# A change to a kernel

A Trainium2 kernel in raw Bass. Each change is traced through the code before it is run; then its result is given, and at the end why.

## The inputs

From the reference program:

~~~python
D_MODEL = 2048
BATCH = 1
SEQ = 256
DEPTH = 2
N_MIXERS = 2
PLE_DIM = 256
D_FF = ((8 * D_MODEL // 3 + 255) // 256) * 256
EPS = 1e-6
GM_WIDTH = D_MODEL
GM_CHUNK = 128
GM_HEAD_DIM = 128
GM_HEADS = GM_WIDTH // GM_HEAD_DIM
S5_WIDTH = D_MODEL
S5_GROUP = 16
S5_GROUPS = S5_WIDTH // S5_GROUP
S5_STATE = 64
DT_MIN = 1e-3
DT_MAX = 1e-1
N_A = (DEPTH + 1) // 2
N_B = DEPTH // 2
kernel_name = "hybrid_gmlp_s5_interleaved_trunk"
~~~

The reference program's inputs, by name, type and shape:

~~~text
x: float32 [1, 256, 2048]
p: float32 [2, 1, 256, 256]
norm_mix: float32 [2, 2048]
norm_ffn: float32 [2, 2048]
norm_ple: float32 [2, 2048]
norm_final: float32 [2048]
gm_w_in: float32 [1, 2048, 4096]
gm_ln_g: float32 [1, 2048]
gm_ln_b: float32 [1, 2048]
gm_w_s: float32 [1, 16, 128, 128]
gm_b_s: float32 [1, 16, 128]
gm_w_out: float32 [1, 2048, 2048]
s5_w_in: float32 [1, 2048, 2048]
s5_a_re: float32 [1, 128, 64]
s5_a_im: float32 [1, 128, 64]
s5_log_dt: float32 [1, 128]
s5_b_re: float32 [1, 128, 64, 16]
s5_b_im: float32 [1, 128, 64, 16]
s5_c_re: float32 [1, 128, 16, 64]
s5_c_im: float32 [1, 128, 16, 64]
s5_d: float32 [1, 2048]
s5_w_out: float32 [1, 2048, 4096]
ffn_w1: float32 [2, 2048, 5632]
ffn_w3: float32 [2, 2048, 5632]
ffn_w2: float32 [2, 5632, 2048]
ple_w_gate: float32 [2, 2048, 2048]
ple_w_proj: float32 [2, 256, 2048]
~~~

## The kernel

This version passes the check below. Parts that the changes do not touch are left out, as marked.

~~~python
import math
from contextlib import ExitStack
import concourse.bass as bass
from concourse import mybir
F32 = mybir.dt.float32
F32R = mybir.dt.float32r
I32 = mybir.dt.int32
ACT = mybir.ActivationFunctionType
ALU = mybir.AluOpType
AX = mybir.AxisListType
P = 128
TOK = 256
D = 2048
KB = D // P
DFF = 5632
NW = 512
QB = NW // P
NT = D // NW
TK = 2
# ... lines 20 to 25 left out
CH = 16
ST = 64
T = 8
NC = TOK // T
PAIRS = GROUPS // 2
QP = 4
GB = 8
DUOS = KB // 2
DP = 2 * QP
STAGES = [("v", NT, 8), ("us", NT, 8), ("out0", NT, 8),
          ("up0a", 2 * FA, 8), ("dn0a", NT, 2 * FA), ("up0b", 2 * FB, 8), ("dn0b", NT, 2 * FB), ("gate0", NT, 9),
# ... lines 37 to 44 stand in the diff
        if name == "out1":
            order += [(name, n, j) for n, j in EARLY]
            order += [(name, n, j) for n in range(3, cols) for j in range(depth)]
        else:
            order += [(name, n, j) for n in range(cols) for j in range(depth)]
    return order
ORDER = plan()
TILES = len(ORDER)
INDEX = {key: t for t, key in enumerate(ORDER)}
DEPTH_OF = {name: depth for name, _, depth in STAGES}
def start(stage, n=0):
# ... lines 56 to 62 left out
COLUMNS = sorted(((end(s, n), s, n) for s, cols, _ in STAGES for n in range(cols)))
ACT_COUNT, Z_COUNT, X_COUNT = {}, {}, {}
for _, s_, n_ in COLUMNS:
    if not taken_by_dve(s_, n_):
        ACT_COUNT[s_, n_] = len(ACT_COUNT) + 1
    if s_ in ("us", "gate0", "gate1") or odd_up(s_, n_) or (s_ == "out1" and n_ % 2):
        Z_COUNT[s_, n_] = len(Z_COUNT) + 1
    if s_ in ("out0", "gate0", "gate1") or s_[:2] == "dn" or (s_ == "out1" and n_ % 2):
        X_COUNT[s_, n_] = len(X_COUNT) + 1
BANKS, OWNER = {}, {}
# ... lines 73 to 79 stand in the diff
            OWNER[c_] = (s_, n_)
TURN_OF = {key: c for c, key in OWNER.items()}
QUADS = [("x", n, n, 4 * n, 0, None, 4 + 2 * (n % 2)) for n in range(NT)]
def quads(stage, cols, block, row, after, per=1):
    for i, n in enumerate(cols):
        QUADS.append((stage, n, i, block + 4 * i, row, end(stage, n) + after, 4))
quads("us", range(NT), 16, None, 1)
quads("out0", range(NT), 0, 2, 1)
quads("up0a", range(1, 2 * FA, 2), 16, None, 1)
quads("up0b", range(1, 2 * FB, 2), 16, None, 1)
quads("dn0b", range(NT), 0, 4, 1)
quads("gate0", range(NT), 24, 1, 2)
quads("out1", range(1, 2 * NT, 2), 24, 3, 2)
quads("up1a", range(1, 2 * FA, 2), 0, None, 1)
quads("up1b", range(1, 2 * FB, 2), 0, None, 1)
quads("dn1b", range(NT), 24, 5, 1)
FIRST_Q = {}
# ... lines 97 to 104 stand in the diff
RMS = {"v": 0, "us": 0, "up0a": 1, "up0b": 1, "gate0": 2, "win": 3, "up1a": 4, "up1b": 4, "gate1": 5}
BUILD_A = [start("up0a", 2 * b) + 9 for b in range(FA)] + [start("dn0a", n) + 5 for n in range(NT)]
BUILD_A += [start("up0b", 2 * b) + 9 for b in range(FB)] + [start("dn0b") + 5]
BUILD_B = [t + 3 for t in BUILD_A]
CT_AT = [start("out0") + 12 + 4 * r for r in range(4)]
MIX_AT = [start("us", n) + 6 for n in range(NT)]
SET_AT = start("v", 1)
WT_AT = [start("v", 2) + 2, start("v", 2) + 6]
# ... lines 113 to 120 stand in the diff
class Chain:
    def __init__(self, eng, sem):
        self.eng, self.sem, self.n = eng, sem, 0
    def __call__(self, ins):
        ins.then_inc(self.sem, 1)
        self.n += 1
        self.eng.wait_ge(self.sem, self.n)
def trunk(nc, x, p, norm_mix, norm_ffn, norm_ple, norm_final, gm_w_in, gm_ln_g, gm_ln_b, gm_w_s, gm_b_s,
          gm_w_out, s5_w_in, s5_a_re, s5_a_im, s5_log_dt, s5_b_re, s5_b_im, s5_c_re, s5_c_im, s5_d,
          s5_w_out, ffn_w1, ffn_w3, ffn_w2, ple_w_gate, ple_w_proj, out):
    ctx = ExitStack()
    with ctx:
        def sem(name):
            return ctx.enter_context(nc.semaphore(name))
        KBYTE = 1024
        ARENA = 207 * KBYTE
# ... lines 137 to 139 left out
        def place(name, shape, dt=F32, at=None):
            size = 4
            for s in shape[1:]:
                size *= s
            if at is None:
                at = top[0]
                top[0] += (size + 31) // 32 * 32
                assert top[0] <= base + ARENA, name
            return nc.alloc_sbuf_tensor_at(name, shape, dt, offset=at)
        X = place("X", [P, 2, D])
        op_at = top[0]
        OP = place("OP", [P, 40, 2 * TOK], F32R)
        RAW = place("RAW", [P, RING, TK * NW])
        WHI = place("WHI", [P, RING, TK * NW], F32R)
        WLO = place("WLO", [P, RING, TK * NW], F32R)
        s_at = top[0]
        S = place("S", [P, 2, NW])
        Z = place("Z", [P, 2, NW])
        pt_at = top[0]
        PT = place("PT", [P, 2, 2 * TOK], F32R)
        IDENT = place("IDENT", [P, P])
        VEC = place("VEC", [P, 8, KB])
        RC = place("RC", [P, 7, 2])
        ROOT = place("ROOT", [P, 2])
        MS = place("MS", [P, 2])
        MSQ = place("MSQ", [P, 2])
        RHO = place("RHO", [P, PAIRS])
        STAT = place("STAT", [P, 2, 4 * 6])
        MV = place("MV", [P, 2, 2])
        LNR = place("LNR", [P, 2, 1])
        EPSB = place("EPSB", [P, 1])
        BSC = place("BSC", [P, HEADS])
        MASKC = place("MASKC", [P, CH])
        HALF = place("HALF", [P, 2])
        f_at = top[0]
        top[0] += 48 * KBYTE + 512
        assert top[0] <= base + ARENA, top[0] - base
        def f_view(name, shape, off, dt=F32):
# ... lines 178 to 180 left out
            assert off * KBYTE + size <= 48 * KBYTE + 512, name
            return place(name, shape, dt, at=f_at + int(off * KBYTE))
        def op_view(name, shape, off, dt=F32):
            return place(name, shape, dt, at=op_at + int(off * KBYTE))
# ... lines 185 to 194 left out
        LAMA = f_view("LAMA", [P, 2, PAIRS, T], 24)
        LAMD = f_view("LAMD", [P, 2, PAIRS, T], 28)
        PW = f_view("PW", [P, 18, PAIRS], 32)
        LP = f_view("LP", [P, 2, T + 1, PAIRS], 36.5)
# ... lines 199 to 203 left out
        ROT = op_view("ROT", [P, 2, PAIRS, NC], 64)
        CN = f_view("CN", [P, 2, KB, ST], 0)
        CT = f_view("CT", [P, 2, PAIRS, CH], 8)
        RA = f_view("RA", [P, 2, PAIRS // 2, NC // 2], 32)
        RB = f_view("RB", [P, 2, PAIRS // 2, NC // 2], 36)
        ROTP = f_view("ROTP", [P, 5, 2, PAIRS], 42)
        QT = f_view("QT", [P, QP, 2, CH, T], 16)
        DT = f_view("DT", [P, QP, 2, CH, T], 20)
        QS = f_view("QS", [P, QP, 2, P], 32)
        EXP = f_view("EXP", [P, T, CH, T], 36)
        TA = f_view("TA", [P, QP, CH, T], 40)
        TB = f_view("TB", [P, QP, CH, T], 42)
        BBAR = f_view("BBAR", [P, 2, QP, CH], 44)
        BB = f_view("BB", [P, 2, QP, 2 * CH], 44.5)
        DG = f_view("DG", [P, CH, T], 45.5)
        BRAW = f_view("BRAW", [P, 2, QP, CH], 46)
        TQ = [f_view(f"TQ{i}", [P, 2, QP, 2, P], 8 * i) for i in range(2)]
        TD = [f_view(f"TD{i}", [P, 2, QP, 2, P], 16 + 8 * i) for i in range(2)] + [op_view("TD2", [P, 2, QP, 2, P], 8)]
        TKK = [f_view(f"TK{i}", [P, 2, GB, P], 32 + 8 * i) for i in range(2)] + [op_view("TK2", [P, 2, GB, P], 16)]
        TE = [op_view(f"TE{i}", [P, 2, DP, NC], 32 + 2 * i) for i in range(2)]
        CA = op_view("CA", [P, 2, DP * NC], 36)
        CB = op_view("CB", [P, 2, DP * NC], 38)
        CV = op_view("CV", [P, 2, DP * NC], 40)
        SD = [op_view(f"SD{i}", [P, 2, DP, NC], 42 + 2 * i) for i in range(2)]
# ... lines 228 to 235 stand in the diff
        PS = ctx.enter_context(nc.psum_tensor("PS", [P, 8, NW], F32))
        tabq = nc.dram_tensor("tabq", (KB, P, QP * 2 * P), F32).ap()
        tabd = nc.dram_tensor("tabd", (KB, P, QP * 2 * P), F32).ap()
        tabk = nc.dram_tensor("tabk", (KB, P, T * P), F32).ap()
        tabe = nc.dram_tensor("tabe", (2, P, PAIRS * NC), F32).ap()
        ud = nc.dram_tensor("ud", (NT, QB, P, T * NC), F32).ap()
        yd = nc.dram_tensor("yd", (DUOS, 2 * GB, CH, T, NC), F32).ap()
        raw_in = [sem(f"raw_in{s}") for s in range(RING)]
        hi_ready = sem("hi_ready")
        lo_ready = sem("lo_ready")
        split_used = sem("split_used")
        act_took = sem("act_took")
# ... lines 248 to 251 left out
        operand_ready = sem("operand_ready")
# ... lines 253 to 296 left out
        exp_ready = sem("exp_ready")
        q_out = sem("q_out")
        d_out = sem("d_out")
        k_out = sem("k_out")
        tq_in = [sem(f"tq_in{i}") for i in range(2)]
        te_in = [sem(f"te_in{i}") for i in range(2)]
        td_in = [sem(f"td_in{i}") for i in range(3)]
        core_ready = sem("core_ready")
        rt_ready = sem("rt_ready")
# ... lines 306 to 320 stand in the diff
        xg_ready = sem("xg_ready")
        on_v = sem("on_v")
        on_s = sem("on_s")
        out_done = sem("out_done")
        block = ctx.enter_context(nc.Block())
        def acc(stage, n):
            b = BANKS[stage, n]
            return PS[:, b:b + 2, :]
        def weight_of(stage, n, j):
# ... lines 330 to 349 left out
        def _(sp):
# ... lines 351 to 375 left out
            for ri, cw in enumerate((s5_c_re, s5_c_im)):
                sp.dma_start(CN[:, ri, :, :], cw[0].rearrange("(b g) c s -> (g c) b s", g=GB)).then_inc(c_in, 16)
            def load_b(b):
                if b:
                    sp.wait_ge(b_used, b)
                for ri, bw in enumerate((s5_b_re, s5_b_im)):
                    sp.dma_start(BRAW[:, ri, :, :], bw[0].rearrange("(q g) s c -> (g s) q c", g=2)[:, QP * b:QP * b + QP, :]
# ... lines 383 to 385 left out
            for i in range(4):
# ... lines 387 to 389 left out
                ri, half = i // 2, i % 2
                size = PAIRS // 2 * NC
                sp.dma_start(tabe[ri, :, size * half:size * half + size],
                             ROT[:, ri, PAIRS // 2 * half:PAIRS // 2 * (half + 1), :].rearrange("p q k -> p (q k)")
# ... lines 394 to 412 left out
            def load_te(d):
                if d >= 2:
                    sp.wait_ge(sd_ready, d - 1)
                sp.dma_start(TE[d % 2][:, :, :, :].rearrange("p r q k -> p r (q k)"),
                             tabe.rearrange("r p n -> p r n")[:, :, DP * NC * d:DP * NC * (d + 1)]).then_inc(te_in[d % 2], 16)
            def load_td(d):
                if set_before(d) is not None:
                    sp.wait_ge(out_of, set_before(d) + 1)
                sp.dma_start(TD[DSET[d]][:, :, :, :, :].rearrange("p b q r n -> p b (q r n)"), duo(tabd, d)).then_inc(td_in[DSET[d]], 16)
            def load_tk(d):
                sp.dma_start(TKK[DSET[d]][:, :, :, :].rearrange("p b g n -> p (b g) n"),
                             tabk[2 * d:2 * d + 2].rearrange("b (g c) (j n) -> (c j) (b g) n", g=GB, j=T)).then_inc(td_in[DSET[d]], 16)
# ... lines 425 to 439 left out
            load_tq(1)
            loads_to(g0 + 23)
            load_te(1)
            loads_to(g0 + 26)
            load_td(1)
            loads_to(g0 + 29)
            load_tk(1)
            loads_to(W0 + 9)
            sp.wait_ge(split_used, W0)
# ... lines 449 to 480 stand in the diff
                    if g == INTO_AT[d - 2] - W0 + 12 + d % 2:
                        load_te(d)
                for d in range(3, DUOS):
                    if g == OUT_AT[set_before(d)] - W0 + 9:
# ... lines 485 to 495 stand in the diff
            sp.dma_start(GF[:, :], norm_final.unsqueeze(0).to_broadcast([P, D])).then_inc(g_in, 16)
            loads_to(TILES)
            rows = lambda th: out[0, P * th:P * th + P, :]
            sp.wait_ge(on_v, 1)
            sp.dma_start(rows(0)[:, 0:3 * NW], ON[:, 0, 0:3 * NW]).then_inc(out_done, 16)
            sp.wait_ge(on_s, 1)
            sp.dma_start(rows(1)[:, 0:3 * NW], ON[:, 1, 0:3 * NW]).then_inc(out_done, 16)
            sp.wait_ge(on_v, 2)
            sp.dma_start(out[0].rearrange("(h p) d -> p h d", p=P)[:, :, 3 * NW:], ON[:, :, 3 * NW:]).then_inc(out_done, 16)
            sp.wait_ge(out_done, 16 * 3)
        @block.gpsimd
        def _(pool):
# ... lines 508 to 533 left out
            for j in range(1, T):
                G_.tensor_copy(LAMA[:, :, :, j], LP[:, :, j, :])
            for j in range(T - 1):
                G_.tensor_copy(LAMD[:, :, :, j], LP[:, :, T - j, :])
            step(G_.tensor_copy(LAMD[:, :, :, T - 1], LP[:, :, 1, :]))
# ... lines 539 to 550 left out
            for m in range(5):
                n = 1 << m
                for h in range(2):
                    pairs = slice(size * h, size * h + size)
                    old = ROT[:, :, pairs, 0:n]
                    turn = lambda ri: ROTP[:, m, ri, pairs].unsqueeze(1).unsqueeze(3).to_broadcast([P, 2, size, n])
# ... lines 557 to 563 left out
            small = lambda i: TA[:, i, :, :].rearrange("p c j -> p (c j)")[:, 0:QP * CH].rearrange("p (q c) -> p q c", q=QP)
            shape = [P, QP, CH, T]
            for b in range(KB):
                pairs = slice(QP * b, QP * b + QP)
                fac = lambda ri: FAC[:, ri, pairs].unsqueeze(2).to_broadcast([P, QP, CH])
# ... lines 569 to 576 left out
                bbar = lambda ri: BBAR[:, ri, :, :].unsqueeze(3).to_broadcast(shape)
                down = lambda ri: LAMD[:, ri, pairs, :].unsqueeze(2).to_broadcast(shape)
# ... lines 579 to 592 left out
                G_.tensor_tensor(BB[:, :, :, :].rearrange("p r q (g c) -> p (r q) g c", g=2),
                                 BBAR[:, :, :, :].rearrange("p r q c -> p (r q) c").unsqueeze(2).to_broadcast([P, 2 * QP, 2, CH]),
                                 HALF[:, :].unsqueeze(1).unsqueeze(3).to_broadcast([P, 2 * QP, 2, CH]), ALU.mult)
# ... lines 596 to 598 left out
                c = lambda ri: CT[:, ri, pairs, :].unsqueeze(3).to_broadcast(shape)
                up = lambda ri: LAMA[:, ri, pairs, :].unsqueeze(2).to_broadcast(shape)
# ... lines 601 to 607 left out
            def decay(d):
                G_.tensor_copy(RT[d % 2][:, :, 1:NC],
                               RHO[:, DP * d:DP * d + DP].unsqueeze(2).to_broadcast([P, DP, NC - 1])).then_inc(rt_ready, 1)
            pool.wait_ge(split_used, end("dn0b", NT - 1))
            for i in range(2):
                G_.memset(RT[i][:, :, 0:1], 0.0)
                last = G_.memset(SD[i][:, :, :, 0:1], 0.0)
            last.then_inc(core_ready, 1)
            for d in range(DUOS):
# ... lines 617 to 625 left out
        def _(act):
            A_ = nc.scalar
            done = [0]
            def section():
# ... lines 630 to 636 left out
                A_.activation(WHI[:, t % RING, :], RAW[:, t % RING, :], ACT.Copy).then_inc(hi_ready, 1)
# ... lines 638 to 640 left out
            def high(q):
                _, n, _, block_, row, _, bank = QUADS[q]
                for h in range(2):
                    act.wait_ge(turned, 2 * q + h + 1)
                    if row is None:
                        A_.activation(OP[:, block_ + 2 * h:block_ + 2 * h + 2, 0:TOK],
                                      PS[:, bank + h, :].rearrange("p (k t) -> p k t", t=TOK), ACT.Copy).then_inc(operand_hi, 1)
                    else:
                        for m in range(2):
                            k = 4 * QUADS[q][2] + 2 * h + m
                            last = A_.activation(OP[:, block_ + 2 * h + m, 0:TOK], PS[:, bank + h, TOK * m:TOK * m + TOK],
                                                 ACT.Identity, scale=VEC[:, row, k:k + 1])
                        last.then_inc(operand_hi, 1)
            def quad_of(stage, n, hook):
                q = FIRST_Q[stage] + n
                until(QUADS[q][5] + 1)
                high(q)
            def take(stage, n, dst, func, scaled=True):
# ... lines 659 to 661 left out
                for th in range(2):
                    if scaled:
                        last = A_.activation(dst(th), acc(stage, n)[:, th, :], func, scale=RC[:, RMS[stage], th:th + 1])
                    else:
                        last = A_.activation(dst(th), acc(stage, n)[:, th, :], func)
                last.then_inc(act_took, 1)
            in_s = lambda th: S[:, th, :]
            in_z = lambda th: Z[:, th, :]
            def root(i):
                act.wait_ge(ms_ready, i + 1)
                A_.activation(ROOT[:, :], MS[:, :], ACT.Sqrt, bias=EPSB[:, 0:1]).then_inc(root_ready, 1)
# ... lines 673 to 678 left out
            A_.activation(VEC[:, :, :].rearrange("p v k -> p (v k)"), PS[:, 6, 0:P], ACT.Copy).then_inc(vec_ready, 1)
# ... lines 680 to 690 left out
            for n in range(NT):
                if n == 1:
                    until(SET_AT + 1)
                    act.wait_ge(set_done, 1)
                    A_.activation(SA[:, :, :], PS[:, 6, 0:3 * PAIRS].rearrange("p (v k) -> p v k", v=3), ACT.Copy)
                    A_.activation(BSC[:, :], PS[:, 6, 3 * PAIRS:3 * PAIRS + HEADS], ACT.Copy).then_inc(p_ready, 1)
                    act.wait_ge(p_turned, 1)
                    A_.activation(PT[:, :, 0:TOK], PS[:, 7, :].rearrange("p (k t) -> p k t", t=TOK), ACT.Copy).then_inc(pt_hi, 1)
                if n == 2:
                    for i in range(2):
                        until(WT_AT[i] + 1)
                        act.wait_ge(wt_done, i + 1)
                        A_.activation(WT[:, 8 * i:8 * i + 8, :].rearrange("p (b h) t -> p b (h t)", b=2),
                                      PS[:, 6:8, :], ACT.Copy).then_inc(wt_ready, 1)
                        if i == 0:
                            act.wait_ge(angle_ready, 1)
                            A_.activation(PW[:, 8:10, :], PW[:, 8:10, :], ACT.Sin).then_inc(sine_ready, 1)
                until(end("v", n))
                take("v", n, lambda th: V[:, th, NW * n:NW * n + NW], ACT.Gelu_apprx_tanh)
            for n in range(NT):
                if n == 0:
                    until(end("v", NT - 1) + 1)
                    act.wait_ge(ln_var, 1)
                    A_.activation(LNR[:, :, :], MV[:, :, 1:2], ACT.Sqrt, bias=EPSB[:, 0:1]).then_inc(ln_root, 1)
# ... lines 715 to 719 left out
            def turn_c(r):
                until(CT_AT[r] + 1)
                act.wait_ge(ct_done, r + 1)
                for ri in range(2):
                    last = A_.activation(CT[:, ri, 4 * QP * r:4 * QP * (r + 1), :].rearrange("p q c -> p (q c)"),
                                         PS[:, 6, 256 * ri:256 * ri + 256], ACT.Copy, scale=(-1.0 if ri else 1.0))
# ... lines 726 to 737 left out
            def tables(b):
# ... lines 739 to 742 left out
                A_.activation(QS[:, :, :, :].rearrange("p (h q) r n -> p h (q r n)", h=2), PS[:, 6:8, :], ACT.Copy).then_inc(qs_ready, 1)
# ... lines 744 to 747 left out
                taps = PS[:, 6, 0:P].rearrange("p (c d) -> p c d", d=T)
                for j in range(T):
                    last = A_.activation(EXP[:, j, :, j:T], taps[:, :, 0:T - j], ACT.Copy)
# ... lines 751 to 772 left out
                        quad_of(stage, n, 2)
                if last:
                    until(end(stage, NT - 1) + 5)
                    root(i)
            ups("up0a", FA, 0)
            for n in range(NT):
                tables(FA + n)
            ups("up0b", FB, FA + NT)
            tables(KB - 1)
# ... lines 782 to 811 stand in the diff
                if W0 + g == end("out1", 1):
                    take("out1", 1, in_s, ACT.Sigmoid, scaled=False)
                if W0 + g == end("out1", 2):
                    act.wait_ge(z_ready, Z_COUNT["out1", 1])
                    take("out1", 2, lambda th: VAL[:, th, :], ACT.Copy, scaled=False)
            quad_of("out1", 0, 2)
            for n in range(1, NT):
                if n > 1:
                    until(end("out1", 2 * n))
                    take("out1", 2 * n, lambda th: VAL[:, th, :], ACT.Copy, scaled=False)
                until(end("out1", 2 * n + 1))
                take("out1", 2 * n + 1, in_s, ACT.Sigmoid, scaled=False)
                quad_of("out1", n, 2)
            until(end("out1", 2 * NT - 1) + 5)
# ... lines 826 to 828 left out
            A_.activation(PT[:, :, 0:TOK], PS[:, 7, :].rearrange("p (k t) -> p k t", t=TOK), ACT.Copy).then_inc(pt_hi, 1)
# ... lines 830 to 836 left out
            A_.activation(ON[:, 1, 0:3 * NW], ON[:, 1, 0:3 * NW], ACT.Copy, scale=RC[:, 6, 1:2]).then_inc(on_s, 1)
        @block.vector
        def _(dve):
# ... lines 840 to 853 left out
            def low(q):
                _, n, _, block_, row, _, bank = QUADS[q]
                for h in range(2):
                    dve.wait_ge(operand_hi, 2 * q + h + 1)
                    if row is None:
                        blocks = slice(block_ + 2 * h, block_ + 2 * h + 2)
                        V_.tensor_tensor(OP[:, blocks, TOK:2 * TOK], PS[:, bank + h, :].rearrange("p (k t) -> p k t", t=TOK),
                                         OP[:, blocks, 0:TOK].bitcast(F32), ALU.subtract).then_inc(operand_ready, 1)
                    else:
                        for m in range(2):
                            k = 4 * QUADS[q][2] + 2 * h + m
                            b = block_ + 2 * h + m
                            last = V_.scalar_tensor_tensor(OP[:, b, TOK:2 * TOK], PS[:, bank + h, TOK * m:TOK * m + TOK],
                                                           VEC[:, row, k:k + 1], OP[:, b, 0:TOK].bitcast(F32),
                                                           ALU.mult, ALU.subtract)
                        last.then_inc(operand_ready, 1)
            def quad_of(stage, n, hook):
                q = FIRST_Q[stage] + n
                until(QUADS[q][5] + 2)
# ... lines 873 to 920 left out
            def v_stats(n):
                dve.wait_ge(act_took, ACT_COUNT["v", n])
# ... lines 923 to 933 left out
            V_.tensor_tensor(PT[:, :, TOK:2 * TOK], PS[:, 7, :].rearrange("p (k t) -> p k t", t=TOK),
# ... lines 935 to 1020 left out
            for n in (1, 2, 4):
                pause()
                last = lambda ri: LP[:, ri, n:n + 1, :].to_broadcast([P, n, PAIRS])
# ... lines 1024 to 1046 left out
            for n in range(NT):
# ... lines 1048 to 1050 left out
                dve.wait_ge(act_took, ACT_COUNT["us", n])
                dve.wait_ge(mixed, n + 1)
                for th in range(2):
                    for m in range(QB):
                        h = QB * n + m
                        c = slice(P * m, P * m + P)
                        last = V_.scalar_tensor_tensor(Z[:, th, c], PS[:, 6 + th, c], BSC[:, h:h + 1], S[:, th, c],
# ... lines 1058 to 1076 left out
            def ups(stage, pairs):
                i_rms = RMS[stage]
                dve.wait_ge(rc_ready, i_rms + 1)
                for i in range(pairs):
# ... lines 1081 to 1084 left out
                    dve.wait_ge(act_took, ACT_COUNT[stage, n - 1])
# ... lines 1086 to 1091 left out
            def gated(stage, n, other):
                dve.wait_ge(act_took, ACT_COUNT[stage, n])
                V_.tensor_tensor(Z[:, :, :], S[:, :, :], other, ALU.mult).then_inc(z_ready, 1)
                dve.wait_ge(z_ready, Z_COUNT[stage, n])
                c = n // 2 if stage == "out1" else n
# ... lines 1097 to 1101 left out
            def gates(stage, i):
                for n in range(NT):
                    until(end(stage, n))
                    gated(stage, n, PS[:, 6:8, :])
                    quad_of(stage, n, 2)
                moments()
                until(end(stage, NT - 1) + 7)
                reciprocal(i)
            ups("up0a", FA)
            for n in range(NT):
                add_acc("dn0a", n)
            ups("up0b", FB)
# ... lines 1114 to 1124 stand in the diff
                both = lambda x_: x_.unsqueeze(1).to_broadcast([P, 2, DP * NC])
                inc = PS[:, 4 + d % 2, :].rearrange("p (r n) -> p r n", r=2)
                dve.wait_ge(te_in[d % 2], 16 * (d // 2 + 1))
                dve.wait_ge(in_done, d + 1)
                V_.tensor_tensor(CA[:, :, :], inc, both(cos), ALU.mult)
                V_.tensor_tensor(CB[:, :, :], inc, both(sin), ALU.mult).then_inc(inc_free, 1)
                dve.wait_ge(inc_free, d + 1)
                V_.tensor_tensor(CV[:, 0, :], CA[:, 0, :], CB[:, 1, :], ALU.add)
                step(V_.tensor_tensor(CV[:, 1, :], CA[:, 1, :], CB[:, 0, :], ALU.subtract))
                dve.wait_ge(rt_ready, d + 1)
                for ri in range(2):
                    last = V_.tensor_tensor_scan(CB[:, ri, :], flat(RT[d % 2][:, :, :]), CV[:, ri, :], 0.0, ALU.mult, ALU.add)
                last.then_inc(rt_used, 1)
                dve.wait_ge(rt_used, d + 1)
                V_.tensor_tensor(CV[:, :, :], CB[:, :, :], both(cos), ALU.mult)
                step(V_.tensor_tensor(CA[:, :, :], CB[:, :, :], both(sin), ALU.mult))
                if d >= 2:
                    dve.wait_ge(out_of, d - 1)
                part = lambda x_, ri: x_[:, ri, :].rearrange("p (q k) -> p q k", k=NC)[:, :, 0:NC - 1]
                V_.tensor_tensor(SD[d % 2][:, 0, :, 1:NC], part(CV, 0), part(CA, 1), ALU.subtract)
                V_.tensor_tensor(SD[d % 2][:, 1, :, 1:NC], part(CV, 1), part(CA, 0), ALU.add).then_inc(sd_ready, 1)
                dve.wait_ge(sd_ready, d + 1)
# ... lines 1147 to 1157 stand in the diff
                        u_chunks(n)
# ... lines 1159 to 1165 stand in the diff
            quad_of("out1", 0, 2)
            for n in range(1, NT):
                until(end("out1", 2 * n + 1))
                gated("out1", 2 * n + 1, VAL[:, :, :])
                quad_of("out1", n, 2)
            moments()
            until(end("out1", 2 * NT - 1) + 7)
            reciprocal(4)
            until(PT1_AT + 2)
            dve.wait_ge(pt_hi, 2)
            V_.tensor_tensor(PT[:, :, TOK:2 * TOK], PS[:, 7, :].rearrange("p (k t) -> p k t", t=TOK),
# ... lines 1177 to 1182 left out
            for n in range(NT):
                until(end("gate1", n))
                gated("gate1", n, PS[:, 6:8, :])
# ... lines 1186 to 1195 left out
        def _(pe):
            T_ = nc.tensor
            def tile(t, dst, block_, first, last_one):
                slot = t % RING
                pe.wait_ge(lo_ready, t + 1)
                for kk in range(TK):
                    f = slice(NW * kk, NW * kk + NW)
                    for th in range(2):
# ... lines 1204 to 1206 left out
                        T_.matmul(dst[:, th, :], hi, WHI[:, slot, f], start=begin, stop=False)
                        T_.matmul(dst[:, th, :], hi, WLO[:, slot, f], start=False, stop=False)
                        last = T_.matmul(dst[:, th, :], lo, WHI[:, slot, f], start=False, stop=finish)
                last.then_inc(split_used, 1)
            def OP_of(k):
                return PT[:, k - 100, :] if k >= 100 else OP[:, k, :]
            def turn(q):
                stage, n, i, _, row, _, bank = QUADS[q]
                if stage == "x":
                    pe.wait_ge(x_in[n], 16)
                    if n == 1:
                        pe.wait_ge(vec_ready, 1)
                    if n >= 2:
# ... lines 1220 to 1225 stand in the diff
                        pe.wait_ge(x_ready, X_COUNT[stage, n])
                for m in range(QB):
                    for th in range(2):
                        src = Z[:, th, P * m:P * m + P] if row is None else X[:, th, NW * i + P * m:NW * i + P * m + P]
                        at = TOK * (m % 2) + P * th
                        last = T_.transpose(PS[:, bank + m // 2, at:at + P], src, IDENT[:, :])
                    if m % 2:
                        last.then_inc(turned, 1)
            def free(stage, n):
# ... lines 1235 to 1238 left out
                if not taken_by_dve(s, m):
                    pe.wait_ge(act_took, ACT_COUNT[s, m])
                elif odd_up(s, m):
                    pe.wait_ge(z_ready, Z_COUNT[s, m])
                else:
                    pe.wait_ge(x_ready, X_COUNT[s, m])
            def set_up():
                pe.wait_ge(operand_ready, 8)
                pe.wait_ge(s5_in, 64)
                pe.wait_ge(ldt_spread, 1)
                for i in range(3):
                    T_.transpose(PS[:, 6, PAIRS * i:PAIRS * i + PAIRS], AN[:, i, :], IDENT[0:PAIRS, 0:PAIRS])
                T_.transpose(PS[:, 6, 3 * PAIRS:3 * PAIRS + HEADS], BS[:, :], IDENT[0:HEADS, 0:HEADS]).then_inc(set_done, 1)
# ... lines 1252 to 1258 stand in the diff
                        last = T_.transpose(PS[:, 7, at:at + P], PN[:, th, P * f:P * f + P], IDENT[:, :])
                last.then_inc(p_turned, 1)
            def turn_ws(i):
                if i == 0:
                    pe.wait_ge(ws_masked, 1)
                    pe.wait_ge(pt_ready, 1)
                    pe.wait_ge(p_ready, 1)
                else:
                    pe.wait_ge(wt_ready, i)
                for h in range(8):
                    last = T_.transpose(PS[:, 6 + h // 4, P * (h % 4):P * (h % 4) + P], WN[:, 8 * i + h, :], IDENT[:, :])
                last.then_inc(wt_done, 1)
            def mix(n):
# ... lines 1272 to 1276 left out
                for th in range(2):
                    for m in range(QB):
                        h = QB * n + m
                        last = T_.matmul(PS[:, 6 + th, P * m:P * m + P], WT[:, h, :], V[:, th, P * h:P * h + P], start=True, stop=True)
                last.then_inc(mixed, 1)
            def turn_c(r):
# ... lines 1283 to 1287 left out
                for ri in range(2):
                    for i in range(4):
                        for g in range(2):
                            at = 4 * QP * CH * ri + QP * CH * i
                            last = T_.matmul(PS[ST * g:ST * g + ST, 6, at:at + QP * CH], CN[:, ri, 4 * r + i, :],
# ... lines 1293 to 1295 left out
            def turn_tables(b):
# ... lines 1297 to 1301 left out
                for i in range(2 * QP):
                    last = T_.transpose(PS[:, 6 + i // 4, P * (i % 4):P * (i % 4) + P],
                                        QT[:, i // 2, i % 2, :, :].rearrange("p c j -> p (c j)"), IDENT[:, :])
                last.then_inc(qt_done, 1)
            def taps(b):
                pe.wait_ge(d_ready, b + 1)
                pe.wait_ge(qs_ready, b + 1)
                T_.matmul(PS[:, 6, 0:P], IDENT[:, :], DG[:, :, :].rearrange("p c j -> p (c j)"), start=True, stop=False)
                for k in range(QP):
                    for ri in range(2):
                        last = T_.matmul(PS[32 * k:32 * k + 32, 6, 0:P], BB[:, ri, k, :],
                                         DT[:, k, ri, :, :].rearrange("p c j -> p (c j)"), start=False, stop=(ri == 1))
# ... lines 1314 to 1317 left out
            def column(stage, n, other=None):
# ... lines 1319 to 1321 left out
                for j in range(depth):
                    t = INDEX[stage, n, j]
                    if stage[:4] == "gate":
                        if j == PROJ_AT:
# ... lines 1326 to 1329 left out
                            tile(t, PS[:, 6:8, :], 100, True, True)
# ... lines 1331 to 1335 left out
                    if n == 0:
                        pe.wait_ge(operand_ready, 2 * FIRST_Q[source] + k + 1)
# ... lines 1338 to 1343 left out
            T_.transpose(PS[:, 6, 0:P], NAT[:, :], IDENT[:, :]).then_inc(vec_turned, 1)
# ... lines 1345 to 1377 left out
            for n in range(NT):
                column("gate0", n)
            def turn_u(n):
                pe.wait_ge(act_took, ACT_COUNT["win", n])
                if n == 0:
                    pe.wait_ge(z_ready, Z_COUNT["gate0", NT - 1])
                else:
                    pe.wait_ge(yp_ready, 2 * n - 2)
                for m in range(QB):
# ... lines 1387 to 1393 stand in the diff
                pe.wait_ge(up_in[i], 16 * (n + 1))
                if d >= 2:
                    pe.wait_ge(inc_free, d - 1)
                for bl in range(2):
                    for q in range(QP):
                        for ri in range(2):
                            for g in range(2):
                                at = DP * NC * ri + NC * (QP * bl + q)
                                last = T_.matmul(PS[ST * g:ST * g + ST, 4 + i, at:at + NC], TQ[i][:, bl, q, ri, ST * g:ST * g + ST],
                                                 UP[n % 2][:, 2 * i + bl, 2 * q + g, :], start=True, stop=True)
                last.then_inc(in_done, 1)
            def out_of_states(d):
                n, i, tab = d // 2, d % 2, DSET[d]
                pe.wait_ge(td_in[tab], 32 * (DSET[:d].count(tab) + 1))
# ... lines 1408 to 1419 stand in the diff
                        for ri in range(2):
# ... lines 1421 to 1427 stand in the diff
                stage, n, j = ORDER[t]
# ... lines 1429 to 1435 stand in the diff
                    pe.wait_ge(y_ready, j + 1)
                tile(t, acc(stage, n), OPERAND[stage][0] + TK * j, j == 0, j == 7)
                if t in AFTER:
                    turn(AFTER[t])
                for m in range(NT):
                    if t == UT_AT[m]:
                        turn_u(m)
                for d in range(DUOS):
                    if t == INTO_AT[d]:
                        into_states(d)
                    if t == OUT_AT[d]:
                        out_of_states(d)
            for n in range(3, 2 * NT):
                free("out1", n)
                for j in range(8):
                    t = INDEX["out1", n, j]
                    tile(t, acc("out1", n), TK * j, j == 0, j == 7)
# ... lines 1453 to 1475 left out
~~~

## The check

Each version is built for the chip and then run in the instruction-level simulator with its race detector on. The run must end, and the outputs must be finite and agree with the reference within bounds. A version can fail by a data race, a semaphore race, a deadlock, NaN or inf, wrong values, a read of memory that it has not written, or a refusal by the build. The simulator fills memory that was never written with NaN and refuses most reads of bytes that still belong to an earlier tile. The race detector takes semaphore waits and drains, with what follows from them, as order. Queue order serves between TensorE's matmuls and transposes, except in the row-tile case below; on another engine it does not order a compute instruction's write after an earlier compute instruction's read, whatever the distance. It also counts as data races, when nothing orders them, two engines on one PSUM bank and 32-partition quadrant, reads included; two matmuls from different row tiles of one tiling mode into one bank and quadrant; and two Pool instructions in which different Q7 cores both read or both write the same 16 partitions, the cores being counted from each operand's start partition. A wait on an engine's compute instruction covers its earlier compute instructions. Most reads of SBUF or PSUM bytes last written under another tensor's name are refused, padding included.

## Change 1, to the kernel above

~~~diff
--- before.py
+++ after.py
@@ -37,8 +37,8 @@
           ("win", NT, 8), ("out1", 2 * NT, 8),
           ("up1a", 2 * FA, 8), ("dn1a", NT, 2 * FA), ("up1b", 2 * FB, 8), ("dn1b", NT, 2 * FB), ("gate1", NT, 9)]
 PROJ_AT = 4
-EARLY = [(n, j) for js in ((0, 1, 2, 3), (4, 5)) for n in (0, 1) for j in js]
-EARLY += [(2, j) for j in range(6)] + [(0, 6), (1, 6), (0, 7), (1, 7), (2, 6), (2, 7)]
+EARLY = [(n, j) for j in range(4) for n in (0, 1)] + [(2, j) for j in range(4)]
+EARLY += [(n, j) for j in range(4, 8) for n in (0, 1, 2)]
 def plan():
     order = []
     for name, cols, depth in STAGES:
@@ -73,7 +73,7 @@
 for s_, n_, j_ in ORDER:
     if j_ == 0:
         if (s_, n_) == ("out1", 2):
-            BANKS[s_, n_] = 4
+            BANKS[s_, n_] = 6
         else:
             c_ = len(OWNER)
             BANKS[s_, n_] = 2 * (c_ % 2)
@@ -97,8 +97,6 @@
 for i_, q_ in enumerate(QUADS):
     FIRST_Q.setdefault(q_[0], i_)
 AFTER = {q_[5]: i_ for i_, q_ in enumerate(QUADS) if q_[5] is not None}
-VAL1 = FIRST_Q["out1"]
-QUADS[VAL1] = QUADS[VAL1][:6] + (6,)
 OPERAND = {"v": (0, "x"), "us": (0, "x"), "out0": (16, "us"), "up0a": (0, "out0"), "dn0a": (16, "up0a"),
            "up0b": (0, "out0"), "dn0b": (16, "up0b"), "gate0": (0, "dn0b"), "win": (24, "gate0"), "out1": (0, None),
            "up1a": (24, "out1"), "dn1a": (0, "up1a"), "up1b": (24, "out1"), "dn1b": (0, "up1b"), "gate1": (24, "dn1b")}
@@ -113,8 +111,11 @@
 PT1_AT = start("up1a") + 5
 W0 = start("win")
 UT_AT = [W0 + 8 * n + 8 for n in range(NT)]
-INTO_AT = [W0 + 8 * (d // 2) + 15 + d % 2 for d in range(DUOS)]
-OUT_AT = [W0 + 8 * (d // 2) + 18 + 2 * (d % 2) for d in range(DUOS)]
+INTO_AT = [W0 + 8 * (d // 2) + 14 + d % 2 for d in range(DUOS)]
+OUT_AT = [W0 + 8 * (d // 2) + 17 + 2 * (d % 2) for d in range(DUOS - 2)] + [W0 + 42, W0 + 43]
+OUT_BANK = [6] * (DUOS - 2) + [4, 4]
+YG_AT = [t + 5 for t in OUT_AT]
+Y_AT = [t + 8 for t in OUT_AT]
 DSET = [0, 1, 2, 0, 1, 0, 1, 0]
 def set_before(d):
     return max((e for e in range(d) if DSET[e] == DSET[d]), default=None)
@@ -228,8 +229,8 @@
         RT = [op_view(f"RT{i}", [P, DP, NC], 46 + i) for i in range(2)]
         UC = place("UC", [P, QB, T, NC], at=pt_at)
         UP = [op_view(f"UP{i}", [P, QB, GB, NC], 24 + 4 * i) for i in range(2)]
-        YP = place("YP", [P, DP, 2, NC], at=s_at)
-        YG = place("YG", [P, 2, T, NC], at=s_at + 2 * KBYTE)
+        YP = [place(f"YP{i}", [P, DP, 2, NC], at=s_at + 2 * KBYTE * i) for i in range(2)]
+        YG = [place(f"YG{i}", [P, 2, T, NC], at=s_at + 2 * KBYTE * i) for i in range(2)]
         VAL = f_view("VAL", [P, 2, NW], 0)
         GF = f_view("GF", [P, D], 0)
         ON = f_view("ON", [P, 2, D], 8)
@@ -306,15 +307,15 @@
         rt_used = sem("rt_used")
         ut_done = sem("ut_done")
         uc_ready = sem("uc_ready")
-        ud_in = sem("ud_in")
+        ud_in = [sem(f"ud_in{h}") for h in range(2)]
         up_in = [sem(f"up_in{d}") for d in range(2)]
         in_done = sem("in_done")
         inc_free = sem("inc_free")
         sd_ready = sem("sd_ready")
         out_of = sem("out_of")
         yp_ready = sem("yp_ready")
-        yd_in = sem("yd_in")
-        yg_in = sem("yg_in")
+        yd_in = [sem(f"yd_in{i}") for i in range(2)]
+        yg_in = [sem(f"yg_in{i}") for i in range(2)]
         y_hi = sem("y_hi")
         y_ready = sem("y_ready")
         g_in = sem("g_in")
@@ -449,32 +450,8 @@
             load_td(2)
             loads_to(W0 + 12)
             load_tk(2)
-            def store_u(n):
-                sp.wait_ge(uc_ready, n + 1)
-                sp.dma_start(ud[n].rearrange("m p n -> p m n"), UC[:, :, :, :].rearrange("p m j k -> p m (j k)")).then_inc(ud_in, 16)
-            def spread_u(n, h):
-                sp.wait_ge(ud_in, 16 * (n + 1))
-                if n >= 2:
-                    sp.wait_ge(out_of, 2 * n - 2)
-                sp.dma_start(UP[n % 2][:, 2 * h:2 * h + 2, :, :].rearrange("p m g k -> p (m g) k"),
-                             ud[n, 2 * h:2 * h + 2].rearrange("m (g c) (j k) -> (c j) (m g) k", g=GB, j=T)).then_inc(up_in[h], 16)
-            def store_y(d):
-                sp.wait_ge(yp_ready, d + 1)
-                sp.dma_start(yd[d].rearrange("g c i k -> (c i) g k"), YP[:, :, :, :].rearrange("p q g k -> p (q g) k")).then_inc(yd_in, 16)
-            def gather_y(d):
-                sp.wait_ge(yd_in, 16 * (d + 1))
-                if d:
-                    sp.wait_ge(y_ready, d)
-                sp.dma_start(YG[:, :, :, :].rearrange("p b i k -> p b (i k)"),
-                             yd[d].rearrange("(b g) c i k -> (g c) b (i k)", b=2)).then_inc(yg_in, 16)
             for g in range(13, 62):
                 loads_to(W0 + g)
-                for n in range(NT):
-                    if g == 8 * n + 18:
-                        store_u(n)
-                    if g == 8 * n + 20:
-                        spread_u(n, 0)
-                        spread_u(n, 1)
                 for d in range(2, DUOS):
                     if g == INTO_AT[d - 2] - W0 + 9:
                         load_tq(d)
@@ -485,11 +462,6 @@
                         load_td(d)
                     if g == OUT_AT[set_before(d)] - W0 + 10:
                         load_tk(d)
-                for d in range(DUOS):
-                    if g == OUT_AT[d] - W0 + 9:
-                        store_y(d)
-                    if g == OUT_AT[d] - W0 + 10:
-                        gather_y(d)
             loads_to(start("up1a") + 4)
             sp.dma_start(PN[:, :, :], p[1, 0].rearrange("(h p) d -> p h d", p=P)).then_inc(p1_in, 16)
             loads_to(start("gate1") + 4)
@@ -782,30 +754,54 @@
             downs("dn0b", 2)
             gates("gate0", 3)
             act.wait_ge(core_ready, 1)
+            def store_u(n):
+                for h in range(2):
+                    act.wait_ge(uc_ready, 2 * n + h + 1)
+                    act.dma_start(ud[n, 2 * h:2 * h + 2].rearrange("m p n -> p m n"),
+                                  UC[:, 2 * h:2 * h + 2, :, :].rearrange("p m j k -> p m (j k)")).then_inc(ud_in[h], 16)
+            def spread_u(n):
+                if n >= 2:
+                    act.wait_ge(out_of, 2 * n - 2)
+                for h in range(2):
+                    act.wait_ge(ud_in[h], 16 * (n + 1))
+                    act.dma_start(UP[n % 2][:, 2 * h:2 * h + 2, :, :].rearrange("p m g k -> p (m g) k"),
+                                  ud[n, 2 * h:2 * h + 2].rearrange("m (g c) (j k) -> (c j) (m g) k", g=GB, j=T)).then_inc(up_in[h], 16)
             def take_y(d):
                 act.wait_ge(out_of, d + 1)
-                if d:
-                    act.wait_ge(yd_in, 16 * d)
+                if d >= 2:
+                    act.wait_ge(y_ready, d - 1)
                 for g in range(2):
-                    last = A_.activation(YP[:, :, g, :], PS[:, 6 + g, 0:DP * NC].rearrange("p (q k) -> p q k", k=NC),
+                    last = A_.activation(YP[d % 2][:, :, g, :], PS[:, OUT_BANK[d] + g, 0:DP * NC].rearrange("p (q k) -> p q k", k=NC),
                                          ACT.Gelu_apprx_tanh)
                 last.then_inc(yp_ready, 1)
+                act.wait_ge(yp_ready, d + 1)
+                act.dma_start(yd[d].rearrange("g c i k -> (c i) g k"), YP[d % 2][:, :, :, :].rearrange("p q g k -> p (q g) k")).then_inc(yd_in[d % 2], 16)
+            def gather_y(d):
+                act.wait_ge(yd_in[d % 2], 16 * (d // 2 + 1))
+                act.dma_start(YG[d % 2][:, :, :, :].rearrange("p b i k -> p b (i k)"),
+                              yd[d].rearrange("(b g) c i k -> (g c) b (i k)", b=2)).then_inc(yg_in[d % 2], 16)
             def y_high(d):
-                act.wait_ge(yg_in, 16 * (d + 1))
+                act.wait_ge(yg_in[d % 2], 16 * (d // 2 + 1))
                 A_.activation(OP[:, 2 * d:2 * d + 2, 0:TOK].rearrange("p b (k i) -> p b k i", i=T),
-                              YG[:, :, :, :].rearrange("p b i k -> p b k i"), ACT.Copy).then_inc(y_hi, 1)
-            for g in range(5, 60):
+                              YG[d % 2][:, :, :, :].rearrange("p b i k -> p b k i"), ACT.Copy).then_inc(y_hi, 1)
+            for g in range(5, 62):
                 until(W0 + g)
                 for n in range(NT):
                     if W0 + g == end("win", n):
                         if n:
-                            act.wait_ge(ut_done, n)
+                            act.wait_ge(ut_done, 2 * n)
                         take("win", n, in_z, ACT.Copy)
+                    if W0 + g == UT_AT[n] + 2:
+                        store_u(n)
+                    if W0 + g == UT_AT[n] + 4:
+                        spread_u(n)
                 for d in range(DUOS):
+                    if W0 + g == Y_AT[d]:
+                        y_high(d)
                     if W0 + g == OUT_AT[d] + 1:
                         take_y(d)
-                    if W0 + g == OUT_AT[d] + 4:
-                        y_high(d)
+                    if W0 + g == YG_AT[d]:
+                        gather_y(d)
                 if W0 + g == end("out1", 0):
                     act.wait_ge(in_done, DUOS)
                     take("out1", 0, lambda th: VAL[:, th, :], ACT.Copy, scaled=False)
@@ -1114,11 +1110,12 @@
             residuals("dn0b", 2)
             gates("gate0", 3)
             def u_chunks(n):
-                dve.wait_ge(ut_done, n + 1)
-                if n:
-                    dve.wait_ge(ud_in, 16 * n)
-                V_.tensor_copy(UC[:, :, :, :], PS[:, 6:8, :].rearrange("p b (h t) -> p (b h) t", h=2).rearrange(
-                    "p m (k j) -> p m j k", j=T)).then_inc(uc_ready, 1)
+                for h in range(2):
+                    dve.wait_ge(ut_done, 2 * n + h + 1)
+                    if n:
+                        dve.wait_ge(ud_in[h], 16 * n)
+                    V_.tensor_copy(UC[:, 2 * h:2 * h + 2, :, :], PS[:, 6 + h, :].rearrange("p (m k j) -> p m j k", m=2, j=T)
+                                   ).then_inc(uc_ready, 1)
             def scan(d):
                 flat = lambda x_: x_.rearrange("p q k -> p (q k)")
                 cos, sin = flat(TE[d % 2][:, 0, :, :]), flat(TE[d % 2][:, 1, :, :])
@@ -1147,11 +1144,11 @@
             def y_low(d):
                 dve.wait_ge(y_hi, d + 1)
                 V_.tensor_tensor(OP[:, 2 * d:2 * d + 2, TOK:2 * TOK].rearrange("p b (k i) -> p b k i", i=T),
-                                 YG[:, :, :, :].rearrange("p b i k -> p b k i"),
+                                 YG[d % 2][:, :, :, :].rearrange("p b i k -> p b k i"),
                                  OP[:, 2 * d:2 * d + 2, 0:TOK].bitcast(F32).rearrange("p b (k i) -> p b k i", i=T),
                                  ALU.subtract).then_inc(y_ready, 1)
             dve.wait_ge(core_ready, 1)
-            for g in range(7, 58):
+            for g in range(7, 62):
                 until(W0 + g)
                 for n in range(NT):
                     if W0 + g == UT_AT[n] + 1:
@@ -1159,7 +1156,7 @@
                 for d in range(DUOS):
                     if W0 + g == INTO_AT[d] + 1:
                         scan(d)
-                    if W0 + g == OUT_AT[d] + 5:
+                    if W0 + g == Y_AT[d] + 1:
                         y_low(d)
                 if W0 + g == end("out1", 1):
                     gated("out1", 1, VAL[:, :, :])
@@ -1220,6 +1217,8 @@
                         pe.wait_ge(operand_ready, 2 * (q - 1))
                 else:
                     pe.wait_ge(operand_ready, 2 * q)
+                    if stage == "out1":
+                        pe.wait_ge(yp_ready, DUOS)
                     if row is None:
                         pe.wait_ge(z_ready, Z_COUNT[stage, n])
                     else:
@@ -1252,7 +1251,7 @@
             def turn_p(layer):
                 pe.wait_ge(p1_in if layer else p_in, 16)
                 if layer:
-                    pe.wait_ge(operand_ready, 2 * (VAL1 + 1))
+                    pe.wait_ge(act_took, ACT_COUNT["out1", 2])
                 for f in range(2):
                     for th in range(2):
                         at = TOK * f + P * th
@@ -1387,7 +1386,8 @@
                     for th in range(2):
                         at = TOK * (m % 2) + P * th
                         last = T_.transpose(PS[:, 6 + m // 2, at:at + P], Z[:, th, P * m:P * m + P], IDENT[:, :])
-                last.then_inc(ut_done, 1)
+                    if m % 2:
+                        last.then_inc(ut_done, 1)
             def into_states(d):
                 n, i = d // 2, d % 2
                 pe.wait_ge(tq_in[i], 16 * (n + 1))
@@ -1408,12 +1408,15 @@
                 pe.wait_ge(sd_ready, d + 1)
                 if d:
                     pe.wait_ge(yp_ready, d)
-                pe.wait_ge(uc_ready, min(n + 2, NT))
+                pe.wait_ge(uc_ready, 2 * min(n + 2, NT))
+                if OUT_BANK[d] == 4:
+                    pe.wait_ge(inc_free, DUOS)
+                bank = OUT_BANK[d]
                 for bl in range(2):
                     for q in range(QP):
                         for g in range(2):
                             at = NC * (QP * bl + q)
-                            T_.matmul(PS[:, 6 + g, at:at + NC], TKK[tab][:, bl, 2 * q + g, :], UP[n % 2][:, 2 * i + bl, 2 * q + g, :],
+                            T_.matmul(PS[:, bank + g, at:at + NC], TKK[tab][:, bl, 2 * q + g, :], UP[n % 2][:, 2 * i + bl, 2 * q + g, :],
                                       start=(at == 0), stop=False, skip_group_check=True)
                 for bl in range(2):
                     for q in range(QP):
@@ -1421,7 +1424,7 @@
                             for g in range(2):
                                 at = NC * (QP * bl + q)
                                 half = slice(ST * g, ST * g + ST)
-                                last = T_.matmul(PS[:, 6 + g, at:at + NC], TD[tab][half, bl, q, ri, :], SD[i][half, ri, QP * bl + q, :],
+                                last = T_.matmul(PS[:, bank + g, at:at + NC], TD[tab][half, bl, q, ri, :], SD[i][half, ri, QP * bl + q, :],
                                                  start=False, stop=(ri == 1), skip_group_check=True)
                 last.then_inc(out_of, 1)
             for t in range(W0, INDEX["out1", 2, 7] + 1):
@@ -1429,7 +1432,7 @@
                 if j == 0:
                     free(stage, n)
                     if (stage, n) == ("out1", 2):
-                        pe.wait_ge(inc_free, DUOS)
+                        pe.wait_ge(yp_ready, DUOS - 2)
                 if n == 0 and stage == "win":
                     pe.wait_ge(operand_ready, 2 * FIRST_Q["gate0"] + j + 1)
                 if n == 0 and stage == "out1":
~~~

### Trace

1. Hunks in order.
 - EARLY is reordered and ("out1",2) moves from bank 4 to bank 6.
 - The VAL1 override goes, so the first out1 quad takes bank 4.
 - INTO_AT and OUT_AT move; OUT_BANK, YG_AT and Y_AT are new; d=6,7 use banks 4,5.
 - YP and YG become pairs aliased on S.
 - ud_in, yd_in and yg_in are split in two.
 - The u and y DMAs leave SP for the scalar queue.
 - take_y, gather_y, y_high and the scalar loop change.
 - u_chunks works by halves; y_low moves to Y_AT+1.
 - PE waits change in turn, turn_p, turn_u, out_of_states and the tile loop.

2. Order, relative to W0. Columns 0 and 1, j=0..3, fill 32..39; column 2, j=0..3, fills 40..43; then j=4 at 44..46, j=5 at 47..49, j=6 at 50..52, j=7 at 53..55. Ends are 54, 55, 56. INTO_AT is 14,15,22,23,30,31,38,39. OUT_AT is 17,19,25,27,33,35,42,43. YG_AT is 22,24,30,32,38,40,47,48. Y_AT is 25,27,33,35,41,43,50,51. All 24 keys occur once and each column keeps rising j.

3. Aliasing of YP[i] and YG[i]. Each is 8*2*32*4 = 2048 bytes, so they cover exactly the same half of S. take_y writes YP, waits `yp_ready, d + 1`, and the DMA reads it. gather_y waits `yd_in[d % 2], 16 * (d // 2 + 1)`, so that read is over before YG lands, and YG is wholly rewritten before its read. Reuse by take_y(d) waits `y_ready, d - 1`, which is y_low(d-2); y_low itself waited for y_high. Names and order hold.

4. Can the scalar engine wait for a y_low whose y_high it has yet to issue? take_y(2) is at 26 and y_high(0) at 25; 28 against 27; 34/33; 36/35; 43/41; 44/43. For d=2, y_low(0) is on DVE at 26, behind u_chunks(2) at 25, which needs `ud_in[h]` ≥ 32 from store_u(1) at scalar trip 18. At trip 26 store_u(2) precedes take_y(2) and needs only u_chunks(2). No cycle shows.

5. Banks 6 and 7. turn_u(1) at 16 waits `yp_ready` ≥ 0, which is no wait. Does anything order it after u_chunks(0)? into_states(0) and (1) at 14 and 15 wait up_in[0] and up_in[1], whose DMAs waited ud_in[h], whose stores waited uc_ready 1 and 2. So both halves were read. turn_u(2) at 24 waits yp_ready 2, and out_of_states(0) waited uc_ready 4. turn_u(3) at 32 waits yp_ready 4 and follows uc_ready 6. out_of_states(4) waits uc_ready 8. Half 0 is copied from bank 6 while PE may transpose into bank 7; those are different banks.

6. Column 2 in bank 6 starts at 40 with `yp_ready, DUOS - 2`, thus after take_y(5). out_of_states(6) and (7) now use banks 4,5, waiting `inc_free, DUOS`, which covers every scan read; d=7 also waits yp_ready 7. The first out1 quad writes bank 4 after `yp_ready, DUOS`. turn_p(1) writes bank 7 after act_took of ("out1",2). No unordered pair shows.

7. UC and UP. u_chunks(n) waits ud_in[h] ≥ 16n before rewriting its half. spread_u(2) waits out_of 2 and spread_u(3) out_of 4, the last users of that UP slot. Could two spreads share up_in[h] in flight? spread_u(1) is at 20, after take_y(0) at 18 waited out_of(0), which follows into_states(1) on PE. spread_u(2) at 28 follows take_y(2), after into_states(3). The parity counters of yd_in and yg_in are each drained before their next use.

8. y_high targets. Block pairs 4..7 cover TD2, 8..11 TK2, 12..13 UP0, 14..15 UP1. y_high(2) follows out_of(2), the only user of set 2. y_high(6) follows out_of(5), UP0's last use; y_high(7) follows out_of(7), UP1's last.

9. Table loads on SP. load_te(2) is at 26 for scan(2) at DVE trip 23; before it was 27 for 24, the same lead. load_te(7) is at 44 for trip 40; load_td(6) at 42 waits out_of 5, from tile 33; load_td(7) at 44 waits out_of 6, from 35. With 12 KiB per ring slot in 207 KiB, RING cannot exceed 4, so SP runs at most four tiles ahead of DVE's splits. None of these waits needs its own consumer.

10. Is y ready in time? Tile 36 needs y_ready 3 (y_low at 34), 38 needs 4 (36), 44 needs 5 (42), 47 needs 6 (44). Tile 50 needs y_ready 7, but y_low(6) comes after DVE's `until(W0 + 51)`. If until insisted on tile 50 being finished, this would deadlock. The body of `until` is left out. The old code called y_low(5) after `until(W0 + 41)` for tile 41, so until(t) needs at most tile t-1 finished; here at most tile 49 is available. The quad code and take signal separate waits after `until`, as in `until(CT_AT[r] + 1)` then `ct_done`, which fits a call that merely issues splits ahead. A lookahead of three tiles or fewer closes it; a full four would hang. Printed lines do not settle this one trip.

11. Tail. S is overwritten by take("out1",1), which follows tile 54 and hence y_ready 8, so YG1 is dead. VAL for column 2 waits z_ready of ("out1",1), issued on DVE at trip 55, inside range(7, 62). Act counts follow ends 54, 55, 56. Extending both loops to 61 needs no later quad: column 3 runs 56..63, and PE's turn after 57 needs x_ready from trip 55.

12. Legality. The scalar queue is one of the two HWDGE issuers the Trainium skill allows, and no DMA casts or transposes. `PS[:, 6 + h, :]` splits 512 as 2*32*8. Two pairs of 2 KiB fit in S's 4 KiB.

13. Weighing: bank, alias and counter checks close. The riskiest item is y_low(6) at trip 51 against tile 50, a possible hang only if the split lookahead equals the whole ring. The new memory reuse of YP/YG is closed by `act.wait_ge(y_ready, d - 1)`. The forecast is a pass, with deadlock the main alternative.

Verdict before the run: it passes the check (chance of passing: 73 in 100).

### Result

The version passed the check. It also gave the right result on a Trainium2 chip.

## Why change 1 passed

A near version deadlocked:

~~~text
DeadlockException: Deadlock detected!
simulate(): machine quiescent with 43 timeline(s) still parked — deadlock:
  core 0 I-1170: parked on SemWait { wait: SyncWait { sync_type: semaphore, id: 105, ant_name: Some("lo_ready"), wait_mode: sem_ge_imm, wait_value: Some(424), wait_reg: None }, receive_overhead_ns: 0 }
  core 0 I-15199: parked on SemWait { wait: SyncWait { sync_type: semaphore, id: 175, ant_name: Some("uc_ready"), wait_mode: sem_ge_imm, wait_value: Some(6), wait_reg: None }, receive_overhead_ns: 29 }
[cut]
~~~

From that version to this one (the hunks that bear on the fault; 2 others are left out):

~~~diff
--- before.py
+++ after.py
@@ -230,6 +230,6 @@
         UC = place("UC", [P, QB, T, NC], at=pt_at)
         UP = [op_view(f"UP{i}", [P, QB, GB, NC], 24 + 4 * i) for i in range(2)]
-        YP = place("YP", [P, DP, 2, NC], at=s_at)
-        YG = place("YG", [P, 2, T, NC], at=s_at + 2 * KBYTE)
+        YP = [place(f"YP{i}", [P, DP, 2, NC], at=s_at + 2 * KBYTE * i) for i in range(2)]
+        YG = [place(f"YG{i}", [P, 2, T, NC], at=s_at + 2 * KBYTE * i) for i in range(2)]
         VAL = f_view("VAL", [P, 2, NW], 0)
         GF = f_view("GF", [P, D], 0)
@@ -769,22 +769,20 @@
             def take_y(d):
                 act.wait_ge(out_of, d + 1)
-                if d:
-                    act.wait_ge(yd_in, 16 * d)
+                if d >= 2:
+                    act.wait_ge(y_ready, d - 1)
                 for g in range(2):
-                    last = A_.activation(YP[:, :, g, :], PS[:, OUT_BANK[d] + g, 0:DP * NC].rearrange("p (q k) -> p q k", k=NC),
+                    last = A_.activation(YP[d % 2][:, :, g, :], PS[:, OUT_BANK[d] + g, 0:DP * NC].rearrange("p (q k) -> p q k", k=NC),
                                          ACT.Gelu_apprx_tanh)
                 last.then_inc(yp_ready, 1)
                 act.wait_ge(yp_ready, d + 1)
-                act.dma_start(yd[d].rearrange("g c i k -> (c i) g k"), YP[:, :, :, :].rearrange("p q g k -> p (q g) k")).then_inc(yd_in, 16)
+                act.dma_start(yd[d].rearrange("g c i k -> (c i) g k"), YP[d % 2][:, :, :, :].rearrange("p q g k -> p (q g) k")).then_inc(yd_in[d % 2], 16)
             def gather_y(d):
-                act.wait_ge(yd_in, 16 * (d + 1))
-                if d:
-                    act.wait_ge(y_ready, d)
-                act.dma_start(YG[:, :, :, :].rearrange("p b i k -> p b (i k)"),
-                              yd[d].rearrange("(b g) c i k -> (g c) b (i k)", b=2)).then_inc(yg_in, 16)
+                act.wait_ge(yd_in[d % 2], 16 * (d // 2 + 1))
+                act.dma_start(YG[d % 2][:, :, :, :].rearrange("p b i k -> p b (i k)"),
+                              yd[d].rearrange("(b g) c i k -> (g c) b (i k)", b=2)).then_inc(yg_in[d % 2], 16)
             def y_high(d):
-                act.wait_ge(yg_in, 16 * (d + 1))
+                act.wait_ge(yg_in[d % 2], 16 * (d // 2 + 1))
                 A_.activation(OP[:, 2 * d:2 * d + 2, 0:TOK].rearrange("p b (k i) -> p b k i", i=T),
-                              YG[:, :, :, :].rearrange("p b i k -> p b k i"), ACT.Copy).then_inc(y_hi, 1)
+                              YG[d % 2][:, :, :, :].rearrange("p b i k -> p b k i"), ACT.Copy).then_inc(y_hi, 1)
             for g in range(5, 62):
                 until(W0 + g)
~~~

The likeliest break is the scalar queue waiting for a y_low whose y_high it has not yet issued. Two YG buffers prevent it. gather_y(d) waits only `yd_in[d % 2], 16 * (d // 2 + 1)`, and reuse is guarded in take_y by `act.wait_ge(y_ready, d - 1)`. For d=2..7, take_y comes at 26, 28, 34, 36, 43, 44 and the needed y_high(d-2) at 25, 27, 33, 35, 41, 43, always earlier on that queue.

The near version had one YG and `act.wait_ge(y_ready, d)` in gather_y. gather_y(1) falls at trip 24 and waits for y_low(0). That needs y_high(0), which stands at trip 25 behind it: a cycle by the code.

The printed part of the message names two of the 43 parked waits, and gather_y's `y_ready` wait is not one of them. `uc_ready` 6 is likely out_of_states(2), whose count is 2*min(1+2, 4) = 6. u_chunks(2) sits behind DVE's `until(W0 + 25)`, likely short of scalar splits. `lo_ready` 424 concerns the tile at W0+27 (W0 = 396), likely SP waiting to reuse a RAW slot.

The deciding rule is from the code: an engine's later instruction cannot satisfy its own earlier wait.

The trace in hindsight. The forecast was right. Step 4 decided it by comparing each take_y with the y_high(d-2) ahead of it; step 3 supplies the `y_ready, d - 1` guard that replaced the wait in gather_y. One detail is false: step 1 lists turn_u among the changed PE waits, but the diff changes only its `ut_done` signal, now given once per half. Step 13 ranked y_low(6) against tile 50 as riskiest; the near version broke at gather_y(1), so step 4's place was the closer one. Step 10 rested on the left-out body of `until`, and step 2's ends on the left-out `end`. The pass settles step 10's open doubt: no hang at that trip, in the simulator or in the chip run reported.

To carry over. When stages on one in-order engine are moved earlier, check for each buffer-reuse wait that the work releasing the buffer is issued on that engine before the wait; if the stages of two trips overlap, one buffer can close a cycle.
